# A change to a kernel

A Trainium2 kernel in raw Bass. Each change is traced through the code before it is run; then its result is given, and at the end why.

## The inputs

From the reference program:

~~~python
D_MODEL = 1024
BATCH = 1
SEQ = 256
DEPTH = 2
CHUNK = 64
Q_BLOCK = 128
ROPE_THETA = 500000.0
HEAD_DIM = 64
MLA_HEADS = 8
DIFF_HEADS = 4
FOX_HEADS = 4
D_MIX = (MLA_HEADS + DIFF_HEADS + FOX_HEADS) * HEAD_DIM
MLA_Q_RANK = 384
MLA_KV_RANK = 256
MLA_NOPE = 64
MLA_ROPE = 32
MLA_V = HEAD_DIM
DIFF_QK = HEAD_DIM // 2
DIFF_V = HEAD_DIM
DIFF_ROT = DIFF_QK // 4
DIFF_W = DIFF_HEADS * HEAD_DIM
FOX_W = FOX_HEADS * HEAD_DIM
IN_SPLITS = (MLA_Q_RANK, MLA_KV_RANK, MLA_ROPE,
             DIFF_W, DIFF_W, DIFF_W,
             FOX_W, FOX_W, FOX_W, FOX_HEADS)
IN_COLS = MLA_Q_RANK + MLA_KV_RANK + MLA_ROPE + 3 * DIFF_W + 3 * FOX_W + FOX_HEADS
N_EXPERTS = 16
N_GROUPS = 4
GROUP_SIZE = N_EXPERTS // N_GROUPS
TOP_K = 2
D_EXPERT = 512
DEEPNORM_ALPHA = (2 * DEPTH) ** 0.25
DEEPNORM_BETA = (8 * DEPTH) ** -0.25
LN_EPS = 1e-5
RMS_EPS = 1e-6
NEG_INF = -1e30
F32 = jnp.float32
D_FF = 2816
FFN_RESIDUAL = 0.5
SSD_HEADS = 16
SSD_HEAD_DIM = 64
SSD_GROUPS = 2
WINDOW = 128
def setup_inputs(seed=0):
    out = dict(first_inputs(seed))
    for name, value in second_inputs(seed + 1).items():
        if name != "x":
            out[name + "_2"] = value
    return out
def setup_inputs(seed=0):
    import zlib
    import numpy as np
    out = dict(_drawn_inputs(seed))
    spreads = {}
    factors = {'mla_q_norm_g': 8.0,
     'mla_kv_norm_g': 3.213,
     'diff_lam_k1': 3.323,
     'diff_subln_g': 2.715,
     'mem_norm_2': 7.332,
     'mem_knorm_2': 8.0,
     'ssd_conv_b_2': 3.858,
     'attn_bqkv_2': 4.569,
     'attn_qnorm_2': 7.84,
     'attn_knorm_2': 8.0,
     'attn_sinks_2': 18.825,
     'attn_bo_2': 4.142,
     'xattn_norm_2': 8.0,
     'xattn_qnorm_2': 8.0}
    for name, (base, spread) in spreads.items():
        noise = np.random.default_rng([zlib.crc32(name.encode()), seed]).standard_normal(out[name].shape)
        drawn = base * np.exp(spread * noise) if base else spread * noise
        out[name] = jnp.asarray(drawn.astype(out[name].dtype))
    for name, factor in factors.items():
        out[name] = (out[name] * factor).astype(out[name].dtype)
    return out
~~~

## The kernel

This version passes the check below. Parts that the changes do not touch are left out, as marked.

~~~python
from collections import Counter, namedtuple
from contextlib import ExitStack
import math
import numpy as np
import concourse.bass as bass
from concourse import mybir
F32 = mybir.dt.float32
F32R = mybir.dt.float32r
I32 = mybir.dt.int32
ACT = mybir.ActivationFunctionType
ALU = mybir.AluOpType
AXX = mybir.AxisListType.X
D, T, DEPTH, HD = 1024, 256, 2, 64
F, NE, FE = 2816, 16, 512
CW = 2048
NS, NR = 3, 3
SCR = 19240
ALPHA = (2 * DEPTH) ** 0.25
NEG = -1e30
# ... lines 20 to 23 left out
def constants():
# ... lines 25 to 29 left out
    q1 = 128 + p
# ... lines 31 to 38 left out
    out["c16"] = np.tile(np.arange(16, 0, -1), (128, 1))
    out["half"] = np.full((128, 8), -0.5)
    return out
# ... lines 42 to 47 stand in the diff
    t = np.arange(256)
    bands = np.zeros((128, 2, 4, 256))
    for w in range(4):
        n = 2 << w
        for s in range(2):
            si = s * 128 + p
            d = t[None, :] - si[:, None]
# ... lines 55 to 67 stand in the diff
        out[name] = (at, a.shape[1])
        at += a.shape[1]
    return out, at
# ... lines 71 to 87 left out
    at = 0
# ... lines 89 to 94 left out
    return sum(c for _, c in ROWS[stage])
# ... lines 96 to 99 left out
        per = CW // w
        kt = K // 128
        for k0 in range(0, kt, per):
            out.append((n0, w, k0, min(per, kt - k0)))
    return out
def pack_moving(W):
    K, N = W.shape
    return [W[k0 * 128:(k0 + n) * 128, n0:n0 + w].reshape(n, 128, w).transpose(1, 0, 2).reshape(-1)
            for n0, w, k0, n in plan_moving(K, N)]
# ... lines 109 to 111 left out
    return np.stack([g, u], axis=1).reshape(-1)
# ... lines 113 to 136 left out
STREAM += [("mem_wkv", sizes_moving(D, 2 * D)), ("ffn10", [CW] * len(plan_gated(F // 128))),
           ("ssd_xbc", [CW] * 6), ("ssd_z", sizes_moving(D, D + 16)), ("pool_in", sizes_moving(D, D)),
           ("pool_w", [CW]), ("out_pool", sizes_moving(D, D)), ("out_ssd", sizes_moving(D, D)),
           ("xwq0", sizes_moving(D, D)), ("xwo0", sizes_moving(D, D)), ("ffn20", [CW] * len(plan_gated(F // 128))),
           ("ffn11", [CW] * len(plan_gated(F // 128))), ("wqkv", sizes_moving(D, 1536)), ("wo", sizes_moving(D, D)),
           ("xwq1", sizes_moving(D, D)), ("xwo1", sizes_moving(D, D)), ("ffn21", [CW] * len(plan_gated(F // 128)))]
def pack_weights(i):
    out = {}
    for l in range(DEPTH):
        out[f"w_in{l}"] = pack_moving(i["w_in"][l])
        out[f"uq{l}"] = pack_moving(i["mla_w_uq"][l])
        out[f"ukv{l}"] = pack_moving(i["mla_w_ukv"][l])
# ... lines 149 to 160 left out
    even, odd = x[:, 0::2].reshape(D, 768), x[:, 1::2].reshape(D, 768)
    out["ssd_xbc"] = [pack_pair(even, odd, f) for f in range(6)]
    pw = i["pool_w_2"][0].reshape(4, 2, 128, 2, 128)
    out["pool_w"] = [pw.transpose(2, 0, 3, 1, 4).reshape(-1)]
    out["out_ssd"] = pack_moving(i["even_out_proj_2"][0][:1024])
    out["out_pool"] = pack_moving(i["even_out_proj_2"][0][1024:])
    out["wqkv"] = pack_moving(i["attn_wqkv_2"][0])
    out["wo"] = pack_moving(i["attn_wo_2"][0])
    return {n: np.concatenate(out[n]) for n, _ in STREAM}
def pack_small(i):
    f = np.float32
    out = {"const": np.concatenate(list(constants().values()), axis=1).astype(f)}
    for n, a in late_constants().items():
# ... lines 174 to 181 left out
    for l in range(DEPTH):
# ... lines 183 to 186 left out
        out[f"row_ln2{l}"] = np.concatenate([i["ln2_g"][l], i["ln2_b"][l]])
        out[f"row_xat{l}"] = i["xattn_qnorm_2"][l]
    out["row_moe"] = i["router_bias"]
    out["row_lnin"] = np.concatenate([i["ln_in_g"], i["ln_in_b"]])
    out["row_ssd"] = np.concatenate([i["ssd_dt_bias_2"][0], i["ssd_a_log_2"][0], i["ssd_d_2"][0]])
    out["row_swa"] = np.concatenate([i["attn_bqkv_2"][0], i["attn_qnorm_2"][0], i["attn_knorm_2"][0],
                                     i["attn_sinks_2"][0], i["attn_bo_2"][0]])
    out["row_mem"] = i["mem_knorm_2"]
    out["x"] = i["x"][0]
    out["mem"] = i["mem_2"][0]
    out["pos"] = np.ascontiguousarray(i["positions"].reshape(2, 128).T)
    out["router"] = np.ascontiguousarray(i["router_w"].reshape(8, 128, 16).transpose(1, 0, 2).reshape(128, 128))
    return out
Mark = namedtuple("Mark", "sem value")
# ... lines 201 to 206 left out
class Clerk:
# ... lines 208 to 214 left out
    def tick(self, *keys, sem=None, by=1):
        sem = sem or self.name
        self.n[sem] += by
        for key in keys:
            self.K.at[key] = Mark(sem, self.n[sem])
        return self.K.sem[sem], by
# ... lines 221 to 223 left out
    def need(self, *keys):
        out = []
        for key in keys:
            if key is None or self.dry:
                continue
            if isinstance(key, list):
                out += self.need(*key)
                continue
            sem, value = key if isinstance(key, Mark) else self.K.at[key]
            if value > self.seen.get(sem, 0):
                self.seen[sem] = value
                out.append((self.K.sem[sem], value))
        return out
    def end(self, stage):
        self.K.at["end", stage, self.name] = self.last
# ... lines 239 to 243 left out
def ends(stage):
    return [("end", stage, e) for e in ENGINES]
# ... lines 246 to 249 left out
        after = Counter(c.n)
# ... lines 251 to 289 left out
    for _ in woven(steps, width):
        pass
def bc(ap, axis, n):
    ap = ap.unsqueeze(axis)
    shape = list(ap.shape)
    shape[axis] = n
# ... lines 296 to 301 stand in the diff
        self.nc, self.d = nc, d
        def sb(name, n, dt=F32):
            return ctx.enter_context(nc.sbuf_tensor(name, [128, n], dt))
        self.stage = [sb(f"stage{i}", CW) for i in range(NS)]
        self.hi = [sb(f"hi{i}", CW, F32R) for i in range(NR)]
        self.lo = [sb(f"lo{i}", CW, F32R) for i in range(NR)]
        self.thi = sb("thi", 8 * T, F32R)
        self.tlo = sb("tlo", 8 * T, F32R)
        self.ahi = sb("ahi", 4 * T, F32R)
        self.alo = sb("alo", 4 * T, F32R)
        self.X = sb("X", 2 * D)
        self.gb_ = sb("gb_", 2 * D)
# ... lines 314 to 316 left out
        self.maskr = sb("maskr", 640, F32R)
        self.identr = self.maskr[:, 0:128]
# ... lines 319 to 324 stand in the diff
                 "d_const", "d_x", "d_rw", "d_row", "d_ln", "d_late", "d_out")
        self.sem = {n: ctx.enter_context(nc.semaphore("s_" + n)) for n in names}
        self.at = {}
        self.ident = self.c("ident")
# ... lines 329 to 351 left out
    def row(self, stage, name):
        a, b = row_at(stage, name)
        return self.rows[:, a:b]
    def x(self, tt):
        return self.X[:, tt * D:(tt + 1) * D]
    def room(self, at, n, count=None):
# ... lines 358 to 363 stand in the diff
        if i >= NS:
            for w in c.need(("hi", i - NS, 1), ("lo", i - NS, 1)):
                s.wait_ge(*w)
        s.dma_start(self.stage[i % NS][:, :n], src).then_inc(*c.tick(("ld", i), sem=f"ld{i % NS}", by=16))
    def split_act(self, a, c):
# ... lines 369 to 373 left out
        for p, (x, y) in enumerate(((0, n // 2), (n // 2, n))):
            for w in c.need(("ld", i), ("used", i - NR) if i >= NR else None):
                a.wait_ge(*w)
            a.activation(self.hi[i % NR][:, x:y], self.stage[i % NS][:, x:y], ACT.Copy).then_inc(
                *c.tick(("hi", i, p), sem="hi"))
# ... lines 379 to 389 left out
                *c.tick(("lo", i, p), sem="lo"))
    def pieces(self, c, name, Kd, N):
        kt = Kd // 128
        turn = 0
        for n0, w, k0, n in plan_moving(Kd, N):
# ... lines 395 to 397 left out
    def moving_pe(self, t, c, S, name, Kd, N, ready, free, src=None, turned=False):
        thi, tlo = src or (self.thi, self.tlo)
        kt = Kd // 128
        turn = 0
        for n0, w, k0, n in plan_moving(Kd, N):
# ... lines 403 to 422 left out
            if early:
# ... lines 424 to 427 left out
                m.then_inc(*c.tick(("used", i), *([(S, name, "mm", turn, tt) for tt in range(2)] if full else []),
                                   sem="used"))
# ... lines 430 to 432 left out
            else:
                part(range(n), range(2)).then_inc(*c.tick(("used", i), sem="used"))
            yield
            turn += full
    def pair_pe(self, t, c, S, name, f, bank, ready, free, turned=False):
        i = c.chunk(name)
        hi, lo = self.hi[i % NR], self.lo[i % NR]
        for x in c.need(("hi", i, 1), ("lo", i, 1), free, None if turned else ready):
            t.wait_ge(*x)
        def part(s, ks):
# ... lines 443 to 450 left out
        if turned:
            for k in range(0, 8, 2):
                for x in c.need(ready[k // 2]):
                    t.wait_ge(*x)
                part(0, (k, k + 1))
# ... lines 456 to 465 stand in the diff
                for tt in range(2):
# ... lines 467 to 477 stand in the diff
                a.activation(hi[:, k0 * T:(k0 + kk) * T], bank[:, :kk * T], ACT.Copy).then_inc(
                    *c.tick((S, tag, "hi", n)))
            else:
# ... lines 481 to 492 stand in the diff
                sl = slice(k0 * T, (k0 + kk) * T)
                v.tensor_tensor(lo[:, sl], bank[:, :kk * T], hi[:, sl].bitcast(F32), ALU.subtract).then_inc(
                    *c.tick((S, tag, "lo", n)))
            else:
                for j in range(kk):
                    sl = slice((k0 + j) * T, (k0 + j + 1) * T)
                    v.scalar_tensor_tensor(lo[:, sl], bank[:, j * T:(j + 1) * T], self.vec(scale, k0 + j),
                                           hi[:, sl].bitcast(F32), ALU.mult, ALU.subtract).then_inc(
                        *c.tick((S, tag, "lo", n)))
    @staticmethod
    def turned(S, tag, kts=8):
        return [(S, tag, "lo", n) for n in range((kts + 1) // 2)]
    def ln_dve(self, v, c, S, src, ready, ln):
        st = [self.st[:, tt * 32:(tt + 1) * 32] for tt in range(2)]
        for tt in range(2):
            for h in range(2):
                for w in c.need(ready):
                    v.wait_ge(*w)
                v.bn_stats(st[tt][:, h * 6:(h + 1) * 6], src[tt][:, h * 512:(h + 1) * 512]).then_inc(*c.tick())
            for w in c.need(c.last):
                v.wait_ge(*w)
            v.bn_aggr(st[tt][:, 12:14], st[tt][:, 0:12]).then_inc(*c.tick())
# ... lines 515 to 517 left out
        for tt in range(2):
# ... lines 519 to 528 left out
        st = [self.st[:, tt * 32:(tt + 1) * 32] for tt in range(2)]
        for tt in range(2):
# ... lines 531 to 554 left out
        for tt in range(2):
            self.rms_act(a, c, S, ("n", tt), src[tt], 1, D, ready[tt], 64 + 8 * tt, junk)
    def rms_x_dve(self, v, c, S, src, out):
        for tt in range(2):
# ... lines 559 to 564 left out
        for tt in range(2):
# ... lines 566 to 573 left out
    def heads_pe(self, t, c, S, tag, src, n, width, ready, banks, free):
        for m, part in enumerate(self.blocks(n)):
            bank = self.bank[banks[m % len(banks)]]
            for w in c.need(ready, (S, tag, "ev", m - len(banks)) if m >= len(banks) else free[m]):
                t.wait_ge(*w)
            for j, (i, tt) in enumerate(part):
                ins = t.transpose(bank[0:width, j * 128:(j + 1) * 128], src(tt, i), self.ident)
            ins.then_inc(*c.tick((S, tag, "tp", m)))
    def heads_act(self, a, c, S, tag, n, width, dst, banks, p0=0, free=None):
        for m, part in enumerate(self.blocks(n)):
            if m % 2 == 0:
                for w in c.need((S, tag, "tp", m), free):
                    a.wait_ge(*w)
                i0 = part[0][0] * T
                a.activation(dst[p0:p0 + width, i0:i0 + len(part) * 128],
                             self.bank[banks[m % len(banks)]][0:width, :len(part) * 128], ACT.Copy).then_inc(
                    *c.tick((S, tag, "ev", m)))
    def heads_dve(self, v, c, S, tag, n, width, dst, banks, p0=0, free=None):
        for m, part in enumerate(self.blocks(n)):
            if m % 2:
                for w in c.need((S, tag, "tp", m), free):
                    v.wait_ge(*w)
                i0 = part[0][0] * T
                v.tensor_copy(dst[p0:p0 + width, i0:i0 + len(part) * 128],
                              self.bank[banks[m % len(banks)]][0:width, :len(part) * 128]).then_inc(
                    *c.tick((S, tag, "ev", m)))
    def heads(self, S, tag, n):
        return [(S, tag, "ev", m) for m in range(len(self.blocks(n)))]
    @staticmethod
    def parts(n):
        def one(u):
            for p in range(4):
                order.append((u, p))
                yield
            order.append((u, 4))
        order = []
        interleave([one(u) for u in range(n)], 2)
        return order
    def attention_pe(self, t, c, S, units, ready, free, sc, pt):
        for u, p in self.parts(len(units)):
            unit = units[u]
            H, nk = len(unit["heads"]), unit["nk"]
            per, nt, dv = 512 // nk, nk // 128, unit["dv"]
# ... lines 617 to 623 stand in the diff
                        t.matmul(bank[:, :hb * nk], self.identr, bc(unit["mask"], 1, hb), start=True, stop=False)
                    m = unit["scores"](t, bank[:, (j % per) * nk:(j % per + 1) * nk], unit["heads"][j],
                                       j % per == per - 1 or j == H - 1)
                m.then_inc(*c.tick((S, "scores", u)))
# ... lines 628 to 650 left out
    def attention_dve(self, v, c, S, units, pt, st2=None):
        for u, p in self.parts(len(units)):
            unit = units[u]
            H, nk = len(unit["heads"]), unit["nk"]
            per, nt, dv, scale = 512 // nk, nk // 128, unit["dv"], unit["scale"]
            c0 = 96 + 80 * (u % 2)
            m, s, x, b = (self.st[:, c0 + 16 * i:c0 + 16 * i + H] for i in range(4))
            if p == 1:
# ... lines 659 to 666 left out
                if "shift" in unit:
                    v.scalar_tensor_tensor(m, m, scale, unit["shift"], ALU.mult, ALU.add).then_inc(*c.tick())
                    for w in c.need(c.last):
# ... lines 670 to 679 stand in the diff
            elif p == 3:
                if "sink" in unit:
                    for w in c.need((S, "expx", u)):
# ... lines 683 to 687 left out
                if "lam" in unit:
                    for w in c.need(c.last):
                        v.wait_ge(*w)
                    v.tensor_scalar(s[:, 1:H:2], s[:, 1:H:2], unit["lam"], None, ALU.mult).then_inc(*c.tick())
# ... lines 692 to 696 left out
            elif p == 4:
                hp = 512 // dv
                for i in range((H + hp - 1) // hp):
                    hb = min(hp, H - i * hp)
                    ps = r3(self.bank[6 + (u + i) % 2][:, :hb * dv], dv)
                    rr = bc(s[:, i * hp:i * hp + hb], 2, dv)
                    for w in c.need((S, "pv", u, i), c.last):
                        v.wait_ge(*w)
                    if "lam" in unit:
                        o8 = r3(st2[:, (u % 2) * 512:(u % 2) * 512 + hb * dv], dv)
                        v.tensor_tensor(o8, ps, rr, ALU.mult).then_inc(*c.tick())
                        for w in c.need(c.last):
# ... lines 709 to 714 stand in the diff
                if "then" in unit:
                    unit["then"](v, c, "dve", (S, "o", u))
    def attention_act(self, a, c, S, units, sc, pt):
        for u, p in self.parts(len(units)):
            unit = units[u]
            H, nk, scale = len(unit["heads"]), unit["nk"], unit["scale"]
            per, nt = 512 // nk, nk // 128
            c0 = 96 + 80 * (u % 2)
            s, x, b = (self.st[:, c0 + 16 * i:c0 + 16 * i + H] for i in (1, 2, 3))
            if p == 2:
                for j in range(H):
                    for w in c.need((S, "bias", u), [(S, "pT", u - 2, n) for n in range(units[u - 2]["nb"])] if u > 1 else None):
                        a.wait_ge(*w)
                    ps = self.bank[PAIRS[u % 2][j // per]][:, (j % per) * nk:(j % per + 1) * nk]
# ... lines 729 to 742 left out
    def gated_pe(self, t, c, S, name, plan, ready, turned, free4, free0, aside=None):
# ... lines 744 to 770 left out
    def gated_act(self, a, c, S, name, plan, at, gate=False, aside=None):
# ... lines 772 to 795 left out
    def gated_dve(self, v, c, S, name, plan, at, gate=False, aside=None):
# ... lines 797 to 813 left out
    def add_dve(self, v, c, S, name, pair_turn, bias=None):
        turn, n0, w, full = pair_turn
# ... lines 816 to 818 left out
        for tt in range(2):
# ... lines 820 to 829 left out
        for _ in self.pieces(c, name, D, D):
# ... lines 831 to 834 left out
    def rms_turn_act(self, a, c, S, before, gain, at):
        xn, junk = self.room(at, D, 2), self.room(at + 2 * D, D)
        self.rms_x_act(a, c, S, [self.x(0), self.x(1)], self.xs(before), junk)
        self.turn_act(a, c, S, "n", 8, scale=gain)
    def rms_turn_dve(self, v, c, S, before, gain, at):
        xn = self.room(at, D, 2)
        self.rms_x_dve(v, c, S, [self.x(0), self.x(1)], xn)
        self.turn_dve(v, c, S, "n", 8, scale=gain)
    def rms_turn_pe(self, t, c, S, at, free):
        xn = self.room(at, D, 2)
        self.turn_pe(t, c, S, "n", lambda tt: xn[tt], 8, self.normed(S), free)
    def begin_act(self, a, c):
        for _ in range(NR - 1):
# ... lines 848 to 853 left out
        for _ in range(NR - 1):
# ... lines 855 to 865 left out
        at = q_at + 4096
        att = self.room(at, 4096)
        qT, kT = self.room(at + 4096, 8 * T), self.room(at + 6144, 8 * T)
# ... lines 869 to 876 left out
        proj, q, kf, vv, att, qT, kT, fqT, fkT, o, y = self.mixer_rooms()
        col = lambda tt, i: self.col(proj, tt, i)
# ... lines 879 to 884 left out
            def scores(t, out, h, last):
                fox = kw.get("fox")
                m = t.matmul(out, qT_[p0:p1, h * T + tt * 128:h * T + tt * 128 + 128], kT_[p0:p1, h * T:h * T + nk],
                             start=False, stop=last and not fox)
                if fox:
                    m = t.matmul(out, lb[0][:, h * 128:(h + 1) * 128], self.zto[:, 128:128 + nk], start=False,
                                 stop=last and tt == 0)
                    if tt:
                        m = t.matmul(out, lb[1][:, h * 128:(h + 1) * 128], self.zto[:, 0:256], start=False, stop=last)
                return m
# ... lines 895 to 897 left out
        def vals(src, h0, two=1):
            return lambda j, k: src(k)[:, (h0 + j // two) * 64:(h0 + j // two + 1) * 64]
        units = []
        for tt, hs in ((0, range(8)), (1, range(4)), (1, range(4, 8))):
# ... lines 902 to 904 left out
        for tt in (0, 1):
            units.append(unit(tt, list(range(4)), 768, 384, fkT, fqT, 0, 64, scale=0.125, shift=cum[tt], fox=True,
                              v=vals(lambda k: col(k, 8), 0)))
        for tt, hs in ((0, range(8)), (1, range(4)), (1, range(4, 8))):
# ... lines 909 to 912 left out
        for tt in range(2):
# ... lines 914 to 929 left out
        S, before = f"mix{l}", "in" if l == 0 else f"moe{l - 1}"
        proj, q, kf, vv, att, qT, kT, fqT, fkT, o, y = self.mixer_rooms()
        col = lambda tt, i: self.col(proj, tt, i)
# ... lines 933 to 936 left out
        for i, _ in enumerate(self.moving_pe(t, c, S, w_in, D, IN_COLS, self.turned(S, "x"), [(None, None)] * 2,
                                             turned=True)):
# ... lines 939 to 947 left out
        for _ in self.moving_pe(t, c, S, uq, 384, 768, self.turned(S, "q", 3), [evs[4], evs[3]], (self.ahi, self.alo), turned=True):
# ... lines 949 to 953 left out
        for _ in self.moving_pe(t, c, S, ukv, 256, 1024, self.turned(S, "kv", 2),
                                [[(S, uq, "ev", turn, tt) for tt in range(2)] for turn in range(2)], turned=True):
# ... lines 956 to 976 left out
        for _ in self.moving_pe(t, c, S, w_out, D, D, self.turned(S, "o"), [(None, None)] * 2, turned=True):
# ... lines 978 to 980 left out
        S, before = f"mix{l}", "in" if l == 0 else f"moe{l - 1}"
        proj, q, kf, vv, att, qT, kT, fqT, fkT, o, y = self.mixer_rooms()
# ... lines 983 to 996 left out
        for i, (turn, n0, w, full) in enumerate(self.pieces(c, w_in, D, IN_COLS)):
# ... lines 998 to 1014 left out
        for turn, n0, w, full in self.pieces(c, uq, 384, 768):
# ... lines 1016 to 1023 left out
        both = self.st[:, 0:8]
# ... lines 1025 to 1029 left out
        a.activation(both, both, ACT.Exp, scale=-1.0).then_inc(*c.tick())
        for w in c.need(c.last):
            a.wait_ge(*w)
        a.activation(both, both, ACT.Ln, bias=1.0).then_inc(*c.tick((S, "lln")))
        for turn, n0, w, full in self.pieces(c, ukv, 256, 1024):
# ... lines 1035 to 1049 left out
        for _ in self.pieces(c, w_out, D, D):
# ... lines 1051 to 1073 left out
        for tt in range(2):
# ... lines 1075 to 1105 left out
        S, before = f"mix{l}", "in" if l == 0 else f"moe{l - 1}"
        proj, q, kf, vv, att, qT, kT, fqT, fkT, o, y = self.mixer_rooms()
        col = lambda tt, i: self.col(proj, tt, i)
        R = lambda n: self.row("mla", n)
# ... lines 1110 to 1133 left out
        for i, (turn, n0, w, full) in enumerate(self.pieces(c, w_in, D, IN_COLS)):
# ... lines 1135 to 1166 left out
        for _ in self.pieces(c, uq, 384, 768):
# ... lines 1168 to 1170 left out
        for tt in range(2):
# ... lines 1172 to 1175 left out
        both, tmp = self.st[:, 0:8], self.st[:, 16:24]
        lb = [proj[tt][:, 0:512] for tt in range(2)]
        for tt in range(2):
# ... lines 1179 to 1189 left out
        for tt in range(2):
            v.tensor_scalar(r3(lb[tt], 128), bc(lf[tt], 2, 128), -8.0, None, ALU.mult).then_inc(*c.tick((S, "lb")))
        for turn, n0, w, full in self.pieces(c, ukv, 256, 1024):
# ... lines 1193 to 1211 left out
        for turn, n0, w, full in self.pieces(c, w_out, D, D):
# ... lines 1213 to 1223 left out
        S, before = f"mix{l}", "in" if l == 0 else f"moe{l - 1}"
        proj, q, kf, vv, att, qT, kT, fqT, fkT, o, y = self.mixer_rooms()
        for w in c.need(ends(before)):
            g.wait_ge(*w)
        for tt in range(2):
# ... lines 1229 to 1238 left out
        R = {"es": self.room(0, 2048), "xT": self.room(2048, 8 * T), "mm": self.room(4096, D, 2)}
# ... lines 1240 to 1255 left out
        S, R = f"moe{l}", self.moe_rooms(l)
# ... lines 1257 to 1266 left out
        for tt in range(2):
# ... lines 1268 to 1287 left out
        S, R = f"moe{l}", self.moe_rooms(l)
# ... lines 1289 to 1334 left out
        S, R = f"moe{l}", self.moe_rooms(l)
# ... lines 1336 to 1347 left out
        b4, h1, h2 = r3(bi, 2), r3(g1, 2), r3(g2, 2)
# ... lines 1349 to 1427 left out
        for turn, n0, w, full in self.pieces(c, "mem_wkv", D, 2 * D):
# ... lines 1429 to 1441 left out
        S, R = f"moe{l}", self.moe_rooms(l)
# ... lines 1443 to 1454 left out
        S, R = f"moe{l}", self.moe_rooms(l)
# ... lines 1456 to 1458 left out
        for tt in range(2):
# ... lines 1460 to 1472 left out
        S, R = f"moe{l}", self.moe_rooms(l)
# ... lines 1474 to 1481 left out
        S, R = f"moe{l}", self.moe_rooms(l)
# ... lines 1483 to 1496 left out
        for tt in range(2):
# ... lines 1498 to 1504 left out
        S, R = f"moe{l}", self.moe_rooms(l)
# ... lines 1506 to 1510 left out
        S, R = f"moe{l}", self.moe_rooms(l)
# ... lines 1512 to 1530 left out
        def turn(f):
            for w in c.need((V, "val", f)):
                t.wait_ge(*w)
            t.transpose(self.bank[4 + f % 4][:, 2 * C:3 * C], R["val"][f % 4], self.ident).then_inc(*c.tick((V, "tp", f)))
# ... lines 1535 to 1617 left out
        def turn(f):
            for w in c.need((V, "tp", f), (V, "down", f - 4 - f % 2) if f >= 4 else None, (V, "alo", f - 4) if f >= 4 else None):
                a.wait_ge(*w)
            a.activation(self.ahi[:, (f % 4) * T:(f % 4) * T + C], self.bank[4 + f % 4][:, 2 * C:3 * C],
                         ACT.Copy).then_inc(*c.tick((V, "ahi", f)))
# ... lines 1623 to 1661 left out
        def turn(f):
            for w in c.need((V, "ahi", f)):
                v.wait_ge(*w)
            v.tensor_tensor(self.alo[:, (f % 4) * T:(f % 4) * T + C], self.bank[4 + f % 4][:, 2 * C:3 * C],
                            self.ahi[:, (f % 4) * T:(f % 4) * T + C].bitcast(F32), ALU.subtract).then_inc(*c.tick((V, "alo", f)))
# ... lines 1667 to 1710 left out
    FFN = {"ffn10": ("ffn1_norm0", "moe1"), "ffn20": ("ffn2_norm0", "cross0"),
# ... lines 1712 to 1789 left out
    def head_scaled(self, v, c, S, tag, x, H, w, gain, col, rows, *done):
        r = self.st[:, col + H:col + 2 * H]
        for y in c.need((S, tag, "r"), c.last):
            v.wait_ge(*y)
        v.tensor_tensor(r3(x, w), r3(x, w), bc(r, 2, w), ALU.mult).then_inc(*c.tick())
        for y in c.need(c.last, rows):
            v.wait_ge(*y)
        v.tensor_tensor(r3(x, w), r3(x, w), bc(gain, 1, H), ALU.mult).then_inc(*c.tick(*done))
# ... lines 1798 to 1801 left out
        def scores(tt):
            def f(t, out, h, last):
                for n in range(2):
                    i = 2 * h + n
                    m = t.matmul(out, qT[:, i * T + tt * 128:i * T + tt * 128 + 128], self.memk[:, i * T:(i + 1) * T],
                                 start=(n == 0), stop=(n == 1))
                return m
            return f
# ... lines 1810 to 1860 left out
    def cross_dve(self, v, c, l):
# ... lines 1862 to 1867 left out
        def scaled(n):
            for tt in range(2):
                self.head_scaled(v, c, S, ("q", n, tt), q[tt][:, n * 512:(n + 1) * 512], 2, 256, self.row("xat", "qn"),
                                 96 + 8 * n + 32 * tt, (S, "rows"), (S, "qn", n, tt))
# ... lines 1872 to 1886 left out
    def cross_pool(self, g, c, l):
        S = f"cross{l}"
        self.rms_x_pool(g, c, S)
        for n in range(2):
            for tt in range(2):
# ... lines 1892 to 1949 stand in the diff
                                turned=True):
            pass
# ... lines 1952 to 1962 stand in the diff
                self.rms_act(a, c, S, ("q", n, tt), x, H, 64, (S, "wqkv", "ev", n, tt), col, junk)
        for i, _ in enumerate(self.pieces(c, "wqkv", D, 1536)):
# ... lines 1965 to 1987 stand in the diff
                self.rms_dve(v, c, S, ("q", n, tt), H, 64, 1e-6, col)
# ... lines 1989 to 1996 stand in the diff
            if full:
                for tt in range(2):
                    for x in c.need((S, "wqkv", "mm", turn, tt), (S, "rows")):
                        v.wait_ge(*x)
                    v.tensor_tensor(qkv[tt][:, n0:n0 + w], self.bank[PAIRS[turn % 2][tt]][:, :w], bias[:, n0:n0 + w],
                                    ALU.add).then_inc(*c.tick((S, "wqkv", "ev", turn, tt)))
            if i in (1, 3):
# ... lines 2004 to 2014 stand in the diff
            self.add_dve(v, c, S, "wo", p, self.row("swa", "bo"))
        c.end(S)
# ... lines 2017 to 2026 stand in the diff
        R = {"xr": self.room(0, D, 2), "xd": self.room(2 * D, D), "z": self.room(3 * D, D, 2),
             "cv": self.room(5 * D, 12 * T)}
# ... lines 2029 to 2040 left out
    def ssd_pe(self, t, c):
# ... lines 2042 to 2044 left out
        free = self.freed("ffn10")
        self.rms_turn_pe(t, c, S, 0, free[4:])
        ready = self.turned(S, "n")
# ... lines 2048 to 2514 left out
    def sync(self, s, c, out):
# ... lines 2516 to 2524 left out
        for l in range(DEPTH):
# ... lines 2526 to 2528 left out
            if l == 0:
                s.dma_start(self.pos, self.d["pos"]).then_inc(*c.tick("pos", sem="d_late", by=16))
# ... lines 2531 to 2536 left out
            s.dma_start(R["es"][0:16, :], self.d["esel"]).then_inc(*c.tick((M, "esel"), sem="d_late", by=16))
            if l == DEPTH - 1:
                for tt in range(2):
                    s.dma_start(R["mm"][tt], self.d["mem"][tt * 128:(tt + 1) * 128, :]).then_inc(
                        *c.tick("mem", sem="d_x", by=16))
# ... lines 2542 to 2545 left out
        s.dma_start(self.rows[:, 640:640 + 8 * T], self.d["bands"]).then_inc(*c.tick(("ssd", "bands"), sem="d_late", by=16))
        self.upto(s, c, "xwq0")
# ... lines 2548 to 2554 stand in the diff
        for tt in range(2):
            for w in c.need(("ffn21", "x", tt)):
                s.wait_ge(*w)
            s.dma_start(out[tt * 128:(tt + 1) * 128, :], self.x(tt)).then_inc(*c.tick(("out", tt), sem="d_out", by=16))
        for w in c.need(("out", 1)):
            s.wait_ge(*w)
def program(nc, d, out):
    with ExitStack() as ctx:
        K = Kernel(nc, ctx, d)
# ... lines 2564 to 2569 left out
        with nc.Block() as block:
            @block.sync
            def _(s):
                K.sync(s, Clerk(K, "sp", False), out)
            @block.tensor
            def _(t):
                K.tensor(t, Clerk(K, "pe", False))
            @block.vector
            def _(v):
                K.vector(v, Clerk(K, "dve", False))
            @block.scalar
            def _(a):
# ... lines 2582 to 2597 left out
~~~

## The check

Each version is built for the chip and then run in the instruction-level simulator with its race detector on. The run must end, and the outputs must be finite and agree with the reference within bounds. A version can fail by a data race, a semaphore race, a deadlock, NaN or inf, wrong values, a read of memory that it has not written, or a refusal by the build. The simulator fills memory that was never written with NaN and refuses most reads of bytes that still belong to an earlier tile.

## Change 1, to the kernel above

~~~diff
--- before.py
+++ after.py
@@ -42,6 +42,9 @@
 def mask_constants():
     c = constants()
     return np.concatenate([c["ident"], c["mchunk"], c["mframe"]], axis=1)
+def parts(x):
+    hi = (np.asarray(x, np.float32).view(np.uint32) & 0xFFFFF000).view(np.float32)
+    return hi, x - hi
 def late_constants():
     p = np.arange(128)
     k = np.arange(256)
@@ -55,13 +58,22 @@
             cnt = np.minimum(t + 1, n)
             bands[:, s, w, :] = ((d >= 0) & (d < n)) / cnt[None, :] - (d == 0)
     dist = (128 + p)[:, None] - k[None, :]
-    slopes = 2.0 ** (-8.0 * (np.arange(16) + 1) / 16)
-    ali = np.where((dist >= 0) & (dist < 128), 0.0, NEG)[:, None, :] - slopes[None, :, None] * dist[:, None, :]
-    ali = np.where(ali > 0.5 * NEG, 8.0 * ali, NEG)
+    window = np.where((dist >= 0) & (dist < 128), 0.0, NEG)
+    slopes = (8.0 * 2.0 ** (-8.0 * (np.arange(16) + 1) / 16)).astype(np.float32).astype(np.float64)
+    ali = np.zeros((128, 4, 256))
+    aliq = np.zeros((128, 2, 128))
+    for h in range(16):
+        at, i = 64 * (h % 2) + 32 * (h // 2 % 2), h // 4
+        near = (slopes[h] * (k - 128.0)).astype(np.float32)
+        ali[at, i], ali[at + 1, i] = parts(near)
+        for j, piece in enumerate(parts(np.full(256, -slopes[h], np.float32))):
+            ali[at + 2 + j, i] = piece
+        aliq[at:at + 2, h // 2 % 2], aliq[at + 2:at + 4, h // 2 % 2] = 1.0, p[None, :]
+    alibi = np.concatenate([window, aliq.reshape(128, -1), ali.reshape(128, -1)], axis=1)
     e = np.zeros((128, 16, 128))
     for i in range(16):
         e[i, i, :] = 1.0
-    return {"esel": e.reshape(128, -1)[:16], "bands": bands.reshape(128, -1), "alibi": ali.reshape(128, -1)}
+    return {"esel": e.reshape(128, -1)[:16], "bands": bands.reshape(128, -1), "alibi": alibi}
 def layout(parts):
     at, out = 0, {}
     for name, a in parts.items():
@@ -296,6 +308,8 @@
     return ap.broadcast_to(shape)
 def r3(ap, b):
     return ap.rearrange("p (a b) -> p a b", b=b)
+def even_odd(ap, w):
+    return ap.rearrange("p (s b d) -> p b s d", b=2, d=w)
 PAIRS = [(0, 1), (2, 3)]
 class Kernel:
     def __init__(self, nc, ctx, d):
@@ -319,6 +333,7 @@
         self.st = sb("st", 288)
         self.small = sb("small", 100)
         self.scr = sb("scr", SCR)
+        self.scr_r = nc.alloc_sbuf_tensor_at("scr_r", [128, SCR], F32R, offset=nc.sbuf_base - 4 * SCR)
         self.rw = self.rows[:, row_len("swa") - 128:row_len("swa")]
         self.bank = [ctx.enter_context(nc.psum_tensor(f"bank{i}", [128, 512], F32)) for i in range(8)]
         names = ("pe", "act", "dve", "pool", "hi", "lo", "used", *(f"ld{i}" for i in range(NS)),
@@ -358,6 +373,8 @@
         if count is None:
             return self.scr[:, at:at + n]
         return [self.scr[:, at + i * n:at + (i + 1) * n] for i in range(count)]
+    def round_room(self, at, n):
+        return self.scr_r[:, at:at + n]
     def load(self, s, c, i):
         name, at, n = self.chunks[i]
         src = self.d[name][at:at + 128 * n].rearrange("(p c) -> p c", p=128)
@@ -456,10 +473,10 @@
         else:
             part(0, range(8))
         part(1, range(8)).then_inc(*c.tick(("used", i), (S, "prod", f), sem="used"))
-    def turn_pe(self, t, c, S, tag, src, kts, ready, free):
+    def turn_pe(self, t, c, S, tag, src, kts, ready, free, b0=4):
         for n, k0 in enumerate(range(0, kts, 2)):
             kk = min(2, kts - k0)
-            bank = self.bank[4 + n % 4]
+            bank = self.bank[b0 + n % 4]
             for w in c.need(ready, free[n]):
                 t.wait_ge(*w)
             for j in range(kk):
@@ -467,11 +484,11 @@
                     m = t.transpose(bank[:, j * T + tt * 128:j * T + tt * 128 + 128],
                                     src(tt)[:, (k0 + j) * 128:(k0 + j + 1) * 128], self.ident)
             m.then_inc(*c.tick((S, tag, "tp", n)))
-    def turn_act(self, a, c, S, tag, kts, scale=None, free=None, hi=None):
-        hi = hi or self.thi
+    def turn_act(self, a, c, S, tag, kts, scale=None, free=None, hi=None, b0=4):
+        hi = self.thi if hi is None else hi
         for n, k0 in enumerate(range(0, kts, 2)):
             kk = min(2, kts - k0)
-            bank = self.bank[4 + n % 4]
+            bank = self.bank[b0 + n % 4]
             for w in c.need((S, tag, "tp", n), free):
                 a.wait_ge(*w)
             if scale is None:
@@ -481,12 +498,12 @@
                 for j in range(kk):
                     a.activation(hi[:, (k0 + j) * T:(k0 + j + 1) * T], bank[:, j * T:(j + 1) * T], ACT.Copy,
                                  scale=self.vec(scale, k0 + j)).then_inc(*c.tick((S, tag, "hi", n)))
-    def turn_dve(self, v, c, S, tag, kts, scale=None, free=None, hi=None, lo=None):
-        hi = hi or self.thi
-        lo = lo or self.tlo
+    def turn_dve(self, v, c, S, tag, kts, scale=None, free=None, hi=None, lo=None, b0=4):
+        hi = self.thi if hi is None else hi
+        lo = self.tlo if lo is None else lo
         for n, k0 in enumerate(range(0, kts, 2)):
             kk = min(2, kts - k0)
-            bank = self.bank[4 + n % 4]
+            bank = self.bank[b0 + n % 4]
             for w in c.need((S, tag, "hi", n), free):
                 v.wait_ge(*w)
             if scale is None:
@@ -617,7 +634,9 @@
             if p == 0:
                 for w in c.need(ready, (S, "exp", u - 2) if u > 1 else free[u]):
                     t.wait_ge(*w)
-                for j in range(H):
+                if "banked" in unit:
+                    m = unit["banked"](t, [self.bank[b] for b in PAIRS[u % 2]], unit["heads"])
+                for j in range(H if "scores" in unit else 0):
                     bank = self.bank[PAIRS[u % 2][j // per]]
                     if "mask" in unit and j % per == 0:
                         hb = min(per, H - j)
@@ -670,10 +689,11 @@
                         v.wait_ge(*w)
                     v.tensor_tensor(b, unit["shift"], m, ALU.subtract).then_inc(*c.tick((S, "bias", u)))
                 elif "sink" in unit:
-                    v.scalar_tensor_tensor(m, m, scale, unit["sink"], ALU.mult, ALU.max).then_inc(*c.tick())
+                    v.scalar_tensor_tensor(r3(m, H // 2), r3(m, H // 2), scale, unit["sink"], ALU.mult, ALU.max).then_inc(
+                        *c.tick())
                     for w in c.need(c.last):
                         v.wait_ge(*w)
-                    v.tensor_tensor(x, unit["sink"], m, ALU.subtract).then_inc(*c.tick())
+                    v.tensor_tensor(r3(x, H // 2), unit["sink"], r3(m, H // 2), ALU.subtract).then_inc(*c.tick())
                     v.tensor_scalar(b, m, -1.0, None, ALU.mult).then_inc(*c.tick((S, "bias", u)))
                 else:
                     v.tensor_scalar(b, m, -scale, None, ALU.mult).then_inc(*c.tick((S, "bias", u)))
@@ -709,6 +729,9 @@
                             v.wait_ge(*w)
                         v.tensor_tensor(r3(unit["out"], dv), o8[:, 0:hb:2, :], o8[:, 1:hb:2, :], ALU.subtract).then_inc(
                             *c.tick((S, "o", u)))
+                    elif "sink" in unit:
+                        v.tensor_tensor(unit["out"], ps.rearrange("p (b s) d -> p b s d", b=2),
+                                        rr.rearrange("p (b s) d -> p b s d", b=2), ALU.mult).then_inc(*c.tick((S, "o", u)))
                     else:
                         v.tensor_tensor(r3(unit["out"], dv)[:, i * hp:i * hp + hb, :], ps, rr, ALU.mult).then_inc(
                             *c.tick((S, "o", u)))
@@ -1892,58 +1915,67 @@
                 self.rms_pool(g, c, S, ("q", n, tt), 2, 96 + 8 * n + 32 * tt)
         c.end(S)
     def swa_rooms(self):
-        ali = self.room(0, 16 * T)
-        junk, qkv = self.room(4096, 64), self.room(4160, 1536, 2)
-        qT, kT, att = self.room(7232, 8 * T), self.room(9280, 2 * T), self.room(9792, D, 4)
-        return ali, junk, qkv, qT, kT, att, [self.gb_[:, 0:D], self.gb_[:, D:2 * D]]
+        R = {"qkv": self.room(0, 1536, 2), "raw": self.room(3072, 1536), "junk": self.room(3072, 64),
+             "att": self.room(6144, D, 4)}
+        fixed = self.round_room(4608, 1536)
+        R["fixed"], R["window"], R["aliq"], R["alik"] = fixed, fixed[:, 0:256], fixed[:, 256:512], fixed[:, 512:1536]
+        at = 6144 + 4096
+        R["n"] = at
+        R["kd"] = self.room(3136, 512, 2)
+        R["qh"], R["ql"] = self.round_room(at, 8 * T), self.round_room(at + 8 * T, 8 * T)
+        R["o"] = [self.gb_[:, 0:D], self.gb_[:, D:2 * D]]
+        return R
     def swa_units(self):
-        ali, junk, qkv, qT, kT, att, o = self.swa_rooms()
-        ali3 = r3(ali, T)
+        R = self.swa_rooms()
+        qkv, o = R["qkv"], R["o"]
         def scores(tt):
-            def f(t, out, h, last):
-                nk = 128 * (tt + 1)
-                t.matmul(out, self.ident, ali3[:, h, 256 - nk:], start=True, stop=False)
-                p0, i, k = h // 8 * 64, h % 8, h // 4 % 2
-                return t.matmul(out, qT[p0:p0 + 64, i * T + tt * 128:i * T + tt * 128 + 128],
-                                kT[p0:p0 + 64, k * T:k * T + nk], start=False, stop=True)
+            nk = 128 * (tt + 1)
+            per = 512 // nk
+            def f(t, banks, heads):
+                for b in range(2):
+                    t.matmul(banks[b][:, :], self.identr, bc(R["window"][:, 256 - nk:256], 1, per), start=True, stop=False)
+                for x, y in ((R["aliq"], R["alik"]), (R["qh"], self.ahi), (R["qh"], self.alo), (R["ql"], self.ahi)):
+                    for j in range(per):
+                        for b in range(2):
+                            h = heads[b * per + j]
+                            p0 = 64 * (h % 2)
+                            if x is R["aliq"]:
+                                x0, y0 = h // 2 % 2 * 128, h // 4 * T + 256 - nk
+                            else:
+                                x0, y0 = h // 2 * T + tt * 128, h // 4 * T
+                            m = t.matmul(banks[b][:, j * nk:(j + 1) * nk], x[p0:p0 + 64, x0:x0 + 128],
+                                         y[p0:p0 + 64, y0:y0 + nk], start=False, stop=(x is R["ql"] and j == per - 1))
+                return m
             return f
         units = []
         for tt, n in ((0, 8), (1, 4)):
             for h0 in range(0, 16, n):
                 units.append(dict(
-                    tt=tt, heads=list(range(h0, h0 + n)), nk=128 * (tt + 1), nb=n * (tt + 1) // 4, dv=64, scale=0.125,
-                    scores=scores(tt), sink=self.row("swa", "sink")[:, h0:h0 + n], out=o[tt][:, h0 * 64:(h0 + n) * 64],
-                    v=lambda j, k, h0=h0: qkv[k][:, 1280 + (h0 + j) // 4 * 64:1280 + (h0 + j) // 4 * 64 + 64]))
+                    tt=tt, heads=[*range(h0, h0 + n, 2), *range(h0 + 1, h0 + n, 2)], nk=128 * (tt + 1), nb=n * (tt + 1) // 4, dv=64, scale=0.125,
+                    banked=scores(tt), sink=even_odd(self.row("swa", "sink")[:, h0:h0 + n], 1)[:, :, :, 0],
+                    out=even_odd(o[tt][:, h0 * 64:(h0 + n) * 64], 64),
+                    v=lambda j, k, kv=[(h0 + 2 * (j % (n // 2)) + j // (n // 2)) // 4 for j in range(n)]:
+                    qkv[k][:, 1280 + kv[j] * 64:1280 + kv[j] * 64 + 64]))
         return units
     @staticmethod
     def strip(qkv, n, tt):
         return qkv[tt][:, n * 512:n * 512 + (512 if n < 2 else 256)], 8 if n < 2 else 4, (96 + 16 * n if n < 2 else 160) + 32 * tt
     def swa_pe(self, t, c):
         S, before = "swa", "ffn11"
-        ali, junk, qkv, qT, kT, att, o = self.swa_rooms()
+        R = self.swa_rooms()
+        qkv, att, o, kd = R["qkv"], R["att"], R["o"], R["kd"]
         free = self.freed(before)
-        self.rms_turn_pe(t, c, S, 4096, free[4:])
-        c.end((S, "n"))
-        for w in c.need(ends((S, "n"))):
-            t.wait_ge(*w)
-        def turn(up, free):
-            self.heads_pe(t, c, S, ("h", up), lambda tt, i: qkv[tt][:, (8 * up + i) * 64:(8 * up + i + 1) * 64], 8, 64,
-                          [(S, "qn", up, tt) for tt in range(2)], (4, 5, 6, 7), free)
-        for i, _ in enumerate(self.moving_pe(t, c, S, "wqkv", D, 1536, self.turned(S, "n"), [free[0:2], free[2:4]],
-                                             turned=True)):
-            if i == 3:
-                turn(0, [None] * 4)
-        h1 = self.heads(S, ("h", 1), 8)
-        turn(1, self.heads(S, ("h", 0), 8))
-        kready = [(S, "qn", 2, tt) for tt in range(2)]
-        for up in range(2):
-            self.heads_pe(t, c, S, ("k", up),
-                          lambda tt, i: qkv[tt][:, 1024 + (2 * up + i) * 64:1024 + (2 * up + i + 1) * 64],
-                          2, 64, kready, (4,), [(S, ("k", 0), "ev", 0) if up else h1[0]])
-        self.attention_pe(t, c, S, self.swa_units(),
-                          [h1, self.heads(S, ("h", 0), 8), (S, ("k", 1), "ev", 0), (S, "alibi")],
-                          [[(S, "wqkv", "ev", 2, tt) for tt in range(2)], [(S, "wqkv", "ev", 1, tt) for tt in range(2)],
-                           [(S, ("k", 1), "ev", 0), h1[1]], h1[2:4]], att[0:2], att[2:4])
+        self.rms_turn_pe(t, c, S, R["n"], free[4:])
+        n_lo = self.turned(S, "n")
+        for i, _ in enumerate(self.moving_pe(t, c, S, "wqkv", D, 1536, n_lo, [free[0:2], free[2:4]], turned=True)):
+            if i == 4:
+                self.turn_pe(t, c, S, "q0", lambda tt: qkv[tt][:, 0:512], 4, [(S, "qn", 0, tt) for tt in range(2)], n_lo[0:2])
+        self.turn_pe(t, c, S, "q1", lambda tt: qkv[tt][:, 512:1024], 4, [(S, "qn", 1, tt) for tt in range(2)], n_lo[2:4], b0=6)
+        self.turn_pe(t, c, S, "k", lambda tt: kd[tt], 4, [(S, "qn", 2, tt) for tt in range(2)], self.turned(S, "q0", 4))
+        q1, k = self.turned(S, "q1", 4), self.turned(S, "k", 4)
+        self.attention_pe(t, c, S, self.swa_units(), [q1, k, (S, "fixed")],
+                          [[(S, "wqkv", "ev", 2, tt) for tt in range(2)], [(S, "wqkv", "ev", 1, tt) for tt in range(2)], k, q1],
+                          att[0:2], att[2:4])
         pt = [(S, "pt", 5, 0), (S, "pt", 5, 1)]
         self.turn_pe(t, c, S, "o", lambda tt: o[tt], 8, (S, "o", 5), pt + [(S, "o", 5)] * 2)
         for _ in self.moving_pe(t, c, S, "wo", D, D, self.turned(S, "o"), [[(S, "exp", 4)] * 2, [(S, "exp", 5)] * 2],
@@ -1952,11 +1984,12 @@
         c.end(S)
     def swa_act(self, a, c):
         S, before = "swa", "ffn11"
-        ali, junk, qkv, qT, kT, att, o = self.swa_rooms()
-        self.rms_turn_act(a, c, S, before, "mix_norm1", 4096)
-        c.end((S, "n"))
-        for w in c.need(ends((S, "n"))):
+        R = self.swa_rooms()
+        qkv, junk, att = R["qkv"], R["junk"], R["att"]
+        self.rms_turn_act(a, c, S, before, "mix_norm1", R["n"])
+        for w in c.need((S, "alibi")):
             a.wait_ge(*w)
+        a.activation(R["fixed"], R["raw"], ACT.Copy).then_inc(*c.tick((S, "fixed")))
         def norm(n):
             for tt in range(2):
                 x, H, col = self.strip(qkv, n, tt)
@@ -1965,23 +1998,20 @@
             self.split_act(a, c)
             if i in (1, 3):
                 norm(i // 2)
-            if i == 3:
-                self.heads_act(a, c, S, ("h", 0), 8, 64, qT, (4, 5, 6, 7))
+            if i == 4:
+                self.turn_act(a, c, S, "q0", 4, hi=R["qh"])
         norm(2)
-        self.heads_act(a, c, S, ("h", 1), 8, 64, qT, (4, 5, 6, 7), p0=64)
-        for up in range(2):
-            self.heads_act(a, c, S, ("k", up), 2, 64, kT, (4,), p0=64 * up)
+        self.turn_act(a, c, S, "q1", 4, hi=R["qh"][:, 4 * T:], b0=6)
+        self.turn_act(a, c, S, "k", 4, hi=self.ahi)
         self.attention_act(a, c, S, self.swa_units(), att[0:2], att[2:4])
         self.turn_act(a, c, S, "o", 8)
         self.add_act(a, c, "wo")
         c.end(S)
     def swa_dve(self, v, c):
         S, before = "swa", "ffn11"
-        ali, junk, qkv, qT, kT, att, o = self.swa_rooms()
-        self.rms_turn_dve(v, c, S, before, "mix_norm1", 4096)
-        c.end((S, "n"))
-        for w in c.need(ends((S, "n"))):
-            v.wait_ge(*w)
+        R = self.swa_rooms()
+        qkv, att = R["qkv"], R["att"]
+        self.rms_turn_dve(v, c, S, before, "mix_norm1", R["n"])
         def norm(n):
             for tt in range(2):
                 x, H, col = self.strip(qkv, n, tt)
@@ -1989,8 +2019,18 @@
         def scaled(n):
             for tt in range(2):
                 x, H, col = self.strip(qkv, n, tt)
-                self.head_scaled(v, c, S, ("q", n, tt), x, H, 64, self.row("swa", "qn" if n < 2 else "kn"), col, None,
-                                 (S, "qn", n, tt))
+                self.head_scaled(v, c, S, ("q", n, tt), x, H, 64, self.row("swa", "qn"), col, None, (S, "qn", n, tt))
+        def doubled():
+            for tt in range(2):
+                x, H, col = self.strip(qkv, 2, tt)
+                r = self.st[:, col + H:col + 2 * H]
+                for w in c.need((S, ("q", 2, tt), "r"), (S, "fixed")):
+                    v.wait_ge(*w)
+                v.tensor_tensor(r3(x, 64), r3(x, 64), bc(r, 2, 64), ALU.mult).then_inc(*c.tick())
+                for w in c.need(c.last):
+                    v.wait_ge(*w)
+                v.tensor_tensor(R["kd"][tt].rearrange("p (h s d) -> p h s d", s=2, d=64), bc(r3(x, 64), 2, 2),
+                                bc(bc(self.row("swa", "kn"), 1, 2), 1, H), ALU.mult).then_inc(*c.tick((S, "qn", 2, tt)))
         bias = self.row("swa", "bqkv")
         for i, (turn, n0, w, full) in enumerate(self.pieces(c, "wqkv", D, 1536)):
             self.split_dve(v, c)
@@ -2004,11 +2044,12 @@
                 norm(i // 2)
             if i in (2, 4):
                 scaled(i // 2 - 1)
-            if i == 3:
-                self.heads_dve(v, c, S, ("h", 0), 8, 64, qT, (4, 5, 6, 7))
+            if i == 4:
+                self.turn_dve(v, c, S, "q0", 4, hi=R["qh"], lo=R["ql"])
         norm(2)
-        self.heads_dve(v, c, S, ("h", 1), 8, 64, qT, (4, 5, 6, 7), p0=64)
-        scaled(2)
+        self.turn_dve(v, c, S, "q1", 4, hi=R["qh"][:, 4 * T:], lo=R["ql"][:, 4 * T:], b0=6)
+        doubled()
+        self.turn_dve(v, c, S, "k", 4, hi=self.ahi, lo=self.alo)
         self.attention_dve(v, c, S, self.swa_units(), att[2:4])
         self.turn_dve(v, c, S, "o", 8)
         for p in self.pieces(c, "wo", D, D):
@@ -2017,10 +2058,9 @@
     def swa_pool(self, g, c):
         S = "swa"
         self.rms_x_pool(g, c, S)
-        c.end((S, "n"))
         for n in range(3):
             for tt in range(2):
-                _, H, col = self.strip(self.swa_rooms()[2], n, tt)
+                _, H, col = self.strip(self.swa_rooms()["qkv"], n, tt)
                 self.rms_pool(g, c, S, ("q", n, tt), H, col)
         c.end(S)
     def ssd_rooms(self):
@@ -2548,7 +2588,7 @@
         self.rows_load(s, c, "xat", "row_xat0", ends("ssd"), ("cross0", "rows"))
         self.upto(s, c, "wqkv")
         self.rows_load(s, c, "swa", "row_swa", ends("ffn11"), ("swa", "rows"))
-        s.dma_start(self.room(0, 16 * T), self.d["alibi"]).then_inc(*c.tick(("swa", "alibi"), sem="d_late", by=16))
+        s.dma_start(self.swa_rooms()["raw"], self.d["alibi"]).then_inc(*c.tick(("swa", "alibi"), sem="d_late", by=16))
         self.upto(s, c, "xwq1")
         self.rows_load(s, c, "xat", "row_xat1", ends("swa"), ("cross1", "rows"))
         self.upto(s, c, None)
~~~

### Trace

1. Hunks in order.
   - `parts` splits a float at mask 0xFFFFF000.
   - `late_constants` makes "alibi" [window 256 | aliq 256 | ali 1024].
   - `even_odd` is a view.
   - `scr_r` is an F32R alias of `scr`, and `round_room` slices it.
   - `turn_*` gain `b0` and `is None` tests.
   - `attention_pe` gets "banked"; the sink branches of `attention_dve` take head order evens then odds.
   - `swa_rooms`, `swa_units` and the swa engine functions are rewritten; the `(S, "n")` barrier goes.
   - The "alibi" DMA goes to `raw`.

2. Constants. For h=0: at=0, i=0. For h=7: at=64+32=96, i=1. For h=15: at=96, i=3. Rows at and at+1 hold the parts of slope·(k-128), and rows at+2 and at+3 the parts of -slope. `aliq` block `h//2%2` has 1 in the first two and p in the last two, and zero elsewhere. The product over rows p0..p0+63 is slope·(k-128-p), which is -slope·dist with the factor 8 already in. For block 0 the rows at 32 and 96 are zero, so the other head sharing column block `h//4` does not leak in. For tt=0 the slice starts at column 256-128=128, so dist is p minus the key index. This agrees with the old table. The width is 256+256+1024=1536, equal to `raw`.

3. Rooms, in elements: qkv 0..3072, raw 3072..4608, junk 3072..3136, kd 3136..4160, fixed 4608..6144, att 6144..10240, qh 10240..12288, ql 12288..14336. The norm's xn is 10240..12288 and its junk 12288..13312. SCR is 19240, so all fit. The overlaps to test are raw with junk and kd, and qh/ql with xn and its junk.

4. Does junk or kd destroy raw before it is read? ACT reads raw in `a.activation(R["fixed"], R["raw"], ACT.Copy)` after waiting for `(S, "alibi")`. Junk is written later by the same ACT queue, in `rms_act`, and only after waiting on `(S, "wqkv", "ev", n, tt)` and on `c.last`, which at the first junk write is the tick of the `fixed` copy. For kd, `doubled` waits on `(S, "fixed")`. Junk ends at 3136, where kd begins.

5. Is xn still being read when qh is written? ACT's `turn_act(... "n" ...)` waited for `(S, "n", "tp", n)` for n=0..3, so every transpose of xn is over before "q0" writes qh. DVE's ql write follows its wait on `(S, "q0", "hi", n)`, which ACT issues after its junk writes. Ordered.

6. Removed barrier: it protected qkv, which formerly overlapped xn. Now qkv is 0..3072 and xn starts at 10240. The alibi DMA comes after `rows_load(... ends("ffn11") ...)`, so raw's bytes are free, and `fixed` follows that DMA.

7. Can the new ACT wait on alibi form a cycle? The sync queue runs `self.upto(s, c, "wqkv")` first, and `load` waits on hi and lo of chunk i-3. If `upto` included all six wqkv chunks, chunk 5 would wait on hi of chunk 2, which the look-ahead in `begin_act` (NR-1 splits) suggests ACT makes after the alibi wait. The body of `upto` is left out. The names passed to it are the first stream of the next stage (xwq0, wqkv, xwq1), which reads as a stop near the stream's start; the printed lines do not show a cycle. This stays open as a risk.

8. Turns. wqkv has 1536/512=3 turns of two chunks, i=0..5. DVE: ev 0 at i=1, `scaled(0)` at i=2, ev 1 at i=3, `scaled(1)` and turn "q0" at i=4. PE after chunk 4 waits for qn 0, made at i=2; ACT at i=4 waits for its tp; DVE at i=4 waits for ACT's hi. No step depends on chunk 5. Afterwards q1 needs qn 1 (DVE i=4), then k needs qn 2 from `doubled`, which DVE runs after turn "q1"; PE issues q1 before k. ACT's order is norm(2), q1, k. No cycle here.

9. Banks. Turn "n" used 4..7. "q0" takes 4,5 with `n_lo[0:2]`; "q1" with b0=6 takes 6,7 with `n_lo[2:4]`; "k" takes 4,5 after `self.turned(S, "q0", 4)`. Attention gets `k` for 4,5 and `q1` for 6,7. Pair (0,1) is freed by ev 2 and pair (2,3) by ev 1. These match.

10. Scores. Unit 0: heads [0,2,4,6,1,3,5,7], nk=128, per=4; bank 0 gets evens (p0=0), bank 1 odds (p0=64). Unit 2: heads [0,2,1,3], per=2, same split. Unit 5: [12,14,13,15]. Could two row tiles meet in one bank, which the Trainium skill's PSUM page says raises a collision? Each bank sees one half-array tile only. The window matmul covers all 128 rows, so it shares row groups with what follows. It has `start=True` over all 512 columns, and every later product accumulates; `stop` falls at ql with j=per-1 for each bank.

11. Operands. q block h//2 has head h at rows 64·(h%2); kd duplicates each KV head, so block h//4 has K in both halves. hi·hi, hi·lo and lo·hi are present. All operands are F32R, written as F32R by ACT or DVE. PE waits for q1 and k lo; q0's writes precede them on ACT and DVE. It also waits for `fixed`. `x is R["aliq"]` compares objects of the one captured dictionary.

12. Sink and output. `r3(m, H//2)` is [p,2,H/2]; sink through `even_odd(...,1)[:, :, :, 0]` is [p,2,H/2], evens first. Output [p,2,n/2,64] pairs with ps split "(b s)", b=2. Three free dimensions remain, within the three-pattern form. The V list for n=4, h0=12 gives 3,3,3,3; for n=8, h0=0 it gives 0,0,1,1,0,0,1,1, as the heads require.

13. `doubled`: x is read after `(S, ("q", 2, tt), "r")`, whose chain begins at ACT's wait on ev 2; the second multiply waits on `c.last`. The shapes are [p,4,2,64] for all operands, and kn's rows were awaited at the evictions.

14. Alias. `offset=nc.sbuf_base - 4 * SCR` directly follows `sb("scr", SCR)`; 76960 bytes is a multiple of 32, so the alias starts at scr's start if the allocator pads no further. How the allocator defines `sbuf_base` is not shown.

15. Weighing: no printed line yields a fault. The remaining risks are the unseen `upto`, the alias's base, and the F32R copy of `fixed`. The riskiest new access is kd and junk over raw, closed by `c.need((S, ("q", 2, tt), "r"), (S, "fixed"))` and ACT's wait on `(S, "wqkv", "ev", n, tt)`. The forecast is a pass.

Verdict before the run: it passes the check (chance of passing: 77 in 100).

### Result

The version passed the check. It also gave the right result on a Trainium2 chip.

## Why change 1 passed

A near version failed with a data race:

~~~text
PsumBankConflict: PSUM bank conflict (core 0): PE WRITE(bank0) and the earlier PE WRITE(bank0) both use PSUM bank 0, partitions 0-31, and nothing orders them: the earlier instruction is PE instruction #11280 and engine PE is only synchronized with PE instructions through #11263. PSUM collision: two Tensor Engine matmuls from different row tiles (stationary operands at SBUF partitions 0 and 64, tiling mode 64x128) write the same PSUM bank quadrant (partitions 0-127 and 0-127) without ordering. The PE array runs different row tiles of one tiling mode concurrently; on trn2 this is NRT error 1004 (PSUM_COLLISION) at 4 or more fp32 columns per matmul and silently wrong sums at 1-2 columns.
[cut]
~~~

From that version to this one (the hunks that bear on the fault; 3 others are left out):

~~~diff
--- before.py
+++ after.py
@@ -64,10 +64,10 @@
     aliq = np.zeros((128, 2, 128))
     for h in range(16):
-        at, i = 64 * (h // 2 % 2) + 32 * (h % 2), h // 4
+        at, i = 64 * (h % 2) + 32 * (h // 2 % 2), h // 4
         near = (slopes[h] * (k - 128.0)).astype(np.float32)
         ali[at, i], ali[at + 1, i] = parts(near)
         for j, piece in enumerate(parts(np.full(256, -slopes[h], np.float32))):
             ali[at + 2 + j, i] = piece
-        aliq[at:at + 2, h % 2], aliq[at + 2:at + 4, h % 2] = 1.0, p[None, :]
+        aliq[at:at + 2, h // 2 % 2], aliq[at + 2:at + 4, h // 2 % 2] = 1.0, p[None, :]
     alibi = np.concatenate([window, aliq.reshape(128, -1), ali.reshape(128, -1)], axis=1)
     e = np.zeros((128, 16, 128))
@@ -312,4 +309,6 @@
 def r3(ap, b):
     return ap.rearrange("p (a b) -> p a b", b=b)
+def even_odd(ap, w):
+    return ap.rearrange("p (s b d) -> p b s d", b=2, d=w)
 PAIRS = [(0, 1), (2, 3)]
 class Kernel:
@@ -691,8 +690,9 @@
                     v.tensor_tensor(b, unit["shift"], m, ALU.subtract).then_inc(*c.tick((S, "bias", u)))
                 elif "sink" in unit:
-                    v.scalar_tensor_tensor(m, m, scale, unit["sink"], ALU.mult, ALU.max).then_inc(*c.tick())
+                    v.scalar_tensor_tensor(r3(m, H // 2), r3(m, H // 2), scale, unit["sink"], ALU.mult, ALU.max).then_inc(
+                        *c.tick())
                     for w in c.need(c.last):
                         v.wait_ge(*w)
-                    v.tensor_tensor(x, unit["sink"], m, ALU.subtract).then_inc(*c.tick())
+                    v.tensor_tensor(r3(x, H // 2), unit["sink"], r3(m, H // 2), ALU.subtract).then_inc(*c.tick())
                     v.tensor_scalar(b, m, -1.0, None, ALU.mult).then_inc(*c.tick((S, "bias", u)))
                 else:
@@ -730,4 +730,7 @@
                         v.tensor_tensor(r3(unit["out"], dv), o8[:, 0:hb:2, :], o8[:, 1:hb:2, :], ALU.subtract).then_inc(
                             *c.tick((S, "o", u)))
+                    elif "sink" in unit:
+                        v.tensor_tensor(unit["out"], ps.rearrange("p (b s) d -> p b s d", b=2),
+                                        rr.rearrange("p (b s) d -> p b s d", b=2), ALU.mult).then_inc(*c.tick((S, "o", u)))
                     else:
                         v.tensor_tensor(r3(unit["out"], dv)[:, i * hp:i * hp + hb, :], ps, rr, ALU.mult).then_inc(
@@ -1930,24 +1933,18 @@
             per = 512 // nk
             def f(t, banks, heads):
-                low, high = heads[0::4] + heads[1::4], heads[2::4] + heads[3::4]
-                for n in range(len(heads) // 4):
-                    for b, part in enumerate(((low, high), (high, low))[n]):
-                        two[b] = [h for h in part if (h - heads[0]) // per == b]
-                        at = (two[b][0] - heads[0]) % per * nk
-                        t.matmul(banks[b][:, at:at + 2 * nk], self.identr, bc(R["window"][:, 256 - nk:256], 1, 2),
-                                 start=True, stop=False)
-                    for x, y in ((R["aliq"], R["alik"]), (R["qh"], self.ahi), (R["qh"], self.alo), (R["ql"], self.ahi)):
-                        for j in range(2):
-                            for b in range(2):
-                                h, p0 = two[b][j], 64 * (two[b][j] // 2 % 2)
-                                at = (h - heads[0]) % per * nk
-                                strip = (2 * (h // 4) + h % 2) * T + tt * 128
-                                if x is R["aliq"]:
-                                    strip = h % 2 * 128
-                                k0 = h // 4 * T + (256 - nk if x is R["aliq"] else 0)
-                                m = t.matmul(banks[b][:, at:at + nk], x[p0:p0 + 64, strip:strip + 128],
-                                             y[p0:p0 + 64, k0:k0 + nk], start=False, stop=(x is R["ql"] and j == 1))
+                for b in range(2):
+                    t.matmul(banks[b][:, :], self.identr, bc(R["window"][:, 256 - nk:256], 1, per), start=True, stop=False)
+                for x, y in ((R["aliq"], R["alik"]), (R["qh"], self.ahi), (R["qh"], self.alo), (R["ql"], self.ahi)):
+                    for j in range(per):
+                        for b in range(2):
+                            h = heads[b * per + j]
+                            p0 = 64 * (h % 2)
+                            if x is R["aliq"]:
+                                x0, y0 = h // 2 % 2 * 128, h // 4 * T + 256 - nk
+                            else:
+                                x0, y0 = h // 2 * T + tt * 128, h // 4 * T
+                            m = t.matmul(banks[b][:, j * nk:(j + 1) * nk], x[p0:p0 + 64, x0:x0 + 128],
+                                         y[p0:p0 + 64, y0:y0 + nk], start=False, stop=(x is R["ql"] and j == per - 1))
                 return m
-            two = [None, None]
             return f
         units = []
@@ -1955,7 +1952,9 @@
             for h0 in range(0, 16, n):
                 units.append(dict(
-                    tt=tt, heads=list(range(h0, h0 + n)), nk=128 * (tt + 1), nb=n * (tt + 1) // 4, dv=64, scale=0.125,
-                    banked=scores(tt), sink=self.row("swa", "sink")[:, h0:h0 + n], out=o[tt][:, h0 * 64:(h0 + n) * 64],
-                    v=lambda j, k, h0=h0: qkv[k][:, 1280 + (h0 + j) // 4 * 64:1280 + (h0 + j) // 4 * 64 + 64]))
+                    tt=tt, heads=[*range(h0, h0 + n, 2), *range(h0 + 1, h0 + n, 2)], nk=128 * (tt + 1), nb=n * (tt + 1) // 4, dv=64, scale=0.125,
+                    banked=scores(tt), sink=even_odd(self.row("swa", "sink")[:, h0:h0 + n], 1)[:, :, :, 0],
+                    out=even_odd(o[tt][:, h0 * 64:(h0 + n) * 64], 64),
+                    v=lambda j, k, kv=[(h0 + 2 * (j % (n // 2)) + j // (n // 2)) // 4 for j in range(n)]:
+                    qkv[k][:, 1280 + kv[j] * 64:1280 + kv[j] * 64 + 64]))
         return units
     @staticmethod
~~~

The place most likely to break is the set of score matmuls on 64-row operands, because their row tile follows `p0` and two row tiles of one tiling mode must not write one bank quadrant unordered.

Here `p0 = 64 * (h % 2)` and `h = heads[b * per + j]`, with heads listed evens then odds. Unit 0 gives bank 0 heads 0, 2, 4, 6, all at rows 0, and bank 1 heads 1, 3, 5, 7, all at rows 64. Units of four heads split 2 and 2. So one bank sees one 64-row tile per unit; the window matmul spans all 128 rows.

The near version kept heads in natural order and used `p0 = 64 * (two[b][j] // 2 % 2)`. Its `low` and `high` each went to either bank: for eight heads, bank 0 got 0 and 1 at rows 0 first, then 2 and 3 at rows 64. The message names exactly that: two PE writes to bank 0, stationary operands at partitions 0 and 64, mode 64x128, nothing ordering them. It does not print which heads; a write for heads 0 or 1 and a later one for heads 2 or 3 are the likely pair.

The rule stands both in the message and in the PSUM page, which leaves the ordering of row tiles in one bank to software. The reordered sink, output and V views keep the new head order right.

The trace in hindsight. Step 10 decided it: it listed the heads per bank and found one half-array tile in each. Steps 3, 8, 9 and 12 recount correctly.



Step 7 rested on the left-out body of `upto` and guessed from the chunk names; step 14 rested on how `sbuf_base` is defined. The pass settles that the build and simulated run end without a cycle and that the alias did not spoil the values. The chip run also gave the right result.

To carry over. When heads at different partition halves share PSUM banks, list for each bank the start partition of every matmul's stationary operand, and check that unordered writes of one tiling mode to one bank quadrant come from one row tile.
